# A change to a kernel

A Trainium2 kernel in raw Bass. Each change is traced through the code before it is run; then its result is given, and at the end why.

## The inputs

From the reference program:

~~~python
D_MODEL = 1024
BATCH = 1
SEQ = 256
DEPTH = 2
CHUNK = 64
Q_BLOCK = 128
EPS = 1e-6
POOL_WIDTH = D_MODEL // 4
POOL_WINDOWS = (2, 4, 8, 16)
POOL_GROUPS = len(POOL_WINDOWS)
POOL_GROUP_DIM = POOL_WIDTH // POOL_GROUPS
FOX_HEAD_DIM = 64
FOX_WIDTH = D_MODEL - POOL_WIDTH
FOX_HEADS = FOX_WIDTH // FOX_HEAD_DIM
SB_WIDTH = D_MODEL // 2
SB_HEAD_DIM = 64
SB_HEADS = SB_WIDTH // SB_HEAD_DIM
MLSTM_WIDTH = D_MODEL - SB_WIDTH
MLSTM_HEADS = 4
MLSTM_HEAD_DIM = MLSTM_WIDTH // MLSTM_HEADS
CONV_WIDTH = 4
D_FF = 7 * D_MODEL // 2
N_EXPERTS = 8
TOP_K = 2
EXPERT_ROWS = 128
EVEN_IN = POOL_WIDTH + 3 * FOX_WIDTH + FOX_HEADS
ODD_IN = 3 * SB_WIDTH + 4 * MLSTM_WIDTH + 2 * MLSTM_HEADS
kernel_name = 'hybrid_pool_fox_stickbreak_mlstm_moe_trunk'
F32 = jnp.float32
_drawn_inputs = setup_inputs
def setup_inputs(seed: int = 0) -> dict:
    key = jax.random.key(seed)
    ks = jax.random.split(key, 24)
    n_even = (DEPTH + 1) // 2
    n_odd = DEPTH // 2
    def dense(k, shape, fan_in):
        return jax.random.normal(k, shape, F32) * fan_in ** -0.5
    def gain(k, shape):
        return 1.0 + 0.1 * jax.random.normal(k, shape, F32)
    return {
        'x': jax.random.normal(ks[0], (BATCH, SEQ, D_MODEL), F32),
        'norm_mix_g': gain(ks[1], (DEPTH, D_MODEL)),
        'norm_ffn_g': gain(ks[2], (DEPTH, D_MODEL)),
        'norm_final_g': gain(ks[3], (D_MODEL,)),
        'ev_w_in': dense(ks[4], (n_even, D_MODEL, EVEN_IN), D_MODEL),
        'ev_b_forget': jax.random.uniform(ks[5], (n_even, FOX_HEADS), F32, 1.0, 6.0),
        'ev_pool_w': dense(ks[6], (n_even, POOL_GROUPS, POOL_GROUP_DIM, POOL_GROUP_DIM), POOL_GROUP_DIM),
        'ev_pool_scale': gain(ks[7], (n_even, POOL_WIDTH)),
        'ev_w_out': dense(ks[8], (n_even, D_MODEL, D_MODEL), D_MODEL),
        'ffn_w_gate': dense(ks[9], (n_even, D_MODEL, D_FF), D_MODEL),
        'ffn_w_up': dense(ks[10], (n_even, D_MODEL, D_FF), D_MODEL),
        'ffn_w_down': dense(ks[11], (n_even, D_FF, D_MODEL), D_FF),
        'od_w_in': dense(ks[12], (n_odd, D_MODEL, ODD_IN), D_MODEL),
        'od_b_igate': 0.1 * jax.random.normal(ks[13], (n_odd, MLSTM_HEADS), F32),
        'od_b_fgate': jax.random.uniform(ks[14], (n_odd, MLSTM_HEADS), F32, 3.0, 6.0),
        'od_conv_w': dense(ks[15], (n_odd, CONV_WIDTH, 2 * MLSTM_WIDTH), CONV_WIDTH),
        'od_head_norm_g': gain(ks[16], (n_odd, MLSTM_HEADS, MLSTM_HEAD_DIM)),
        'od_w_out': dense(ks[17], (n_odd, D_MODEL, D_MODEL), D_MODEL),
        'moe_w_router': dense(ks[18], (n_odd, D_MODEL, N_EXPERTS), D_MODEL),
        'moe_w_gate': dense(ks[19], (n_odd, N_EXPERTS, D_MODEL, D_FF), D_MODEL),
        'moe_w_up': dense(ks[20], (n_odd, N_EXPERTS, D_MODEL, D_FF), D_MODEL),
        'moe_w_down': dense(ks[21], (n_odd, N_EXPERTS, D_FF, D_MODEL), D_FF),
    }
def setup_inputs(seed=0):
    import zlib
    import numpy as np
    out = dict(_drawn_inputs(seed))
    spreads = {}
    factors = {'od_b_igate': 200.0}
    for name, (base, spread) in spreads.items():
        noise = np.random.default_rng([zlib.crc32(name.encode()), seed]).standard_normal(out[name].shape)
        drawn = base * np.exp(spread * noise) if base else spread * noise
        out[name] = __import__('jax').numpy.asarray(drawn.astype(out[name].dtype))
    for name, factor in factors.items():
        out[name] = (out[name] * factor).astype(out[name].dtype)
    return out
~~~

## The kernel

This version passes the check below. Parts that the changes do not touch are left out, as marked.

~~~python
from contextlib import ExitStack
import numpy as np
import concourse.bass as bass
from concourse import mybir
F32 = mybir.dt.float32
F32R = mybir.dt.float32r
I32 = mybir.dt.int32
ALU = mybir.AluOpType
ACT = mybir.ActivationFunctionType
AX = mybir.AxisListType.X
P = 128
SEQ = 256
T = SEQ // P
DM = 1024
DK = DM // P
# ... lines 16 to 18 left out
HD = 64
# ... lines 20 to 22 left out
TAPS = 4
# ... lines 24 to 26 left out
NE = 8
GRP = 32
NG = 3
SLOTS = NG * GRP
NQ = P // GRP
NOVER = (2 * SEQ) // (SLOTS + 1)
NITEM = NE + NOVER
# ... lines 34 to 43 left out
N_FFN = N_WO0 + WO_PIECES
# ... lines 45 to 48 left out
PARTS = ((0, 2048), (2048, 1536))
WIDTHS = tuple(width // NQ for _, width in PARTS)
# ... lines 51 to 103 left out
    def fill(self, name, bank, signals=1):
        self.count[bank] += 1
        self.signals[bank] += signals
        self.uses[name] = (bank, self.count[bank], self.signals[bank])
# ... lines 108 to 125 left out
FFN_ORDER = []
# ... lines 127 to 131 left out
def ends_a_fill(key):
    kind, c, h = key
# ... lines 134 to 136 left out
FFN_COUNTED = [k for k in FFN_ORDER if ends_a_fill(k) is None]
EXPERT_ORDER = [(kind, part, k) for part in range(len(PARTS)) for kind in "gu" for k in range(DK)]
# ... lines 139 to 141 left out
def piece_size(key):
    kind, part, _ = key
    return PIECE if kind == "d" else PARTS[part][1]
def ends_a_product(key):
    kind, part, k = key
# ... lines 147 to 149 left out
def ring_places():
    at, turn, places = 0, 0, []
    for key in EXPERT_ORDER:
        if at == RING:
            at, turn = 0, turn + 1
        assert at + piece_size(key) <= RING
        places.append((turn, at))
        at += piece_size(key)
# ... lines 158 to 164 left out
    before = (turn - 1) % TURNS
# ... lines 166 to 168 left out
DN = DM // NQ
# ... lines 170 to 173 left out
FIRST_ROWS = [rows for k in range(0, DK + 2, 2) for rows in ((0, k), (1, k - 2), (1, k - 1)) if 0 <= rows[1] < DK]
def plan_banks():
    banks = Banks()
# ... lines 177 to 243 left out
    for k in range(DK):
        banks.fill(("gather", 0, k), NG + k % NG)
    for k in range(DK):
        banks.fill(("gather", 1, k), 6 + k % 2)
    before = list(banks.count), list(banks.signals)
    for half in range(2):
        banks.fill(("sgt", half), 7)
    for part in range(len(PARTS)):
        for r in range(NG):
            banks.fill(("mg", part, r), r, NQ)
            banks.fill(("mu", part, r), NG + r, NQ)
# ... lines 255 to 261 stand in the diff
    uses, bank_fills_per_item, bank_signals_per_item = plan_banks()
    with ExitStack() as ctx:
        def sb(name, shape, dt=F32):
            return ctx.enter_context(nc.sbuf_tensor(name, shape, dt))
        def sem(name):
            return ctx.enter_context(nc.semaphore(name))
        bank = [ctx.enter_context(nc.psum_tensor(f"bank{b}", [P, 512], F32)) for b in range(8)]
# ... lines 269 to 276 left out
        expert_used = [sem(f"expert_used{q}") for q in range(NQ)]
        def ps(use):
            return bank[uses[use][0]][:, :]
        def filled(use, item=0):
            b, _, n = uses[use]
            return s_filled[b], n + item * bank_signals_per_item[b]
        def drained(use, item=0):
            b, n, _ = uses[use]
            return s_drained[b], n + item * bank_fills_per_item[b]
# ... lines 286 to 289 left out
        def open_bank(pe, use, item=0):
# ... lines 291 to 303 left out
        hn = sb("hn", [P, T, DM])
# ... lines 305 to 308 left out
        g_row = sb("g_row", [P, DM])
# ... lines 310 to 319 left out
        rstd = sb("rstd", [P, 5, T])
# ... lines 321 to 359 left out
        ml_h = hn[:, :, 0:512]
        ml_o = hn[:, :, 512:1024]
        xg_all, xg, m_act_t, sel, sel_q, sgt = layout(
            arena, (NE, DK, SLOTS), (DK, SLOTS), (NG, D_FF // P, GRP), (T, SLOTS), (T, NQ * SLOTS), (NG, SEQ))
        assert taken[0] <= ARENA and T * NE * SLOTS <= NG * D_FF // P * GRP
        m_silu, m_act, y_e = layout(expert_rows, (NG, 512), (NG, 512), (NG, DN))
# ... lines 366 to 371 left out
        (r_log, r_cmp, r_eq, r_rank, r_sel, r_max, r_e, r_sum, r_gate, r_pos, r_cnt, r_over, r_more, r_oc, r_pick,
         r_nth, r_prod, pos_i, gate_i, r_eidf) = layout(
            s_cols, (T, NE), (T * NE, NE), (T * NE, NE), (T, NE), (T, NE), (T, 1), (T, NE), (T, 1), (T, NE),
            (T, NE), (T, NE), (NE,), (NE,), (NE,), (NEXTRA, NE), (NEXTRA, NE), (NEXTRA * T, NE), (NITEM + 1, T),
            (NITEM + 1, T), (1 + NEXTRA,))
# ... lines 377 to 436 left out
        mh_inv = sem("mh_inv")
        mh_rstd = sem("mh_rstd")
        md_ready = sem("md_ready")
        r_in = sem("r_in")
        r_exp = sem("r_exp")
# ... lines 442 to 448 stand in the diff
            return (n + RAW_FIRST) % RAW
        def piece(buf, n, rows):
            return buf[:, raw_slot(n) if buf is raw else n % SPLITS, :].rearrange("p (k f) -> p k f", k=rows)
        def raw_landed(n):
            slot, turn = raw_slot(n), (n + RAW_FIRST) // RAW
            return raw_full[slot], 16 * (turn + (slot >= RAW_FIRST))
        def used(n):
# ... lines 456 to 464 left out
            key = FFN_ORDER[n - N_FFN]
            fill = ends_a_fill(key)
            if fill is not None:
                return filled(fill)
            return ffn_piece_used, FFN_COUNTED.index(key) + 1
        def split_done(n):
            return split_ready, n + 1
        def product(key):
            kind, part, _ = key
            return ("md", DOWN_ORDER[-1]) if kind == "d" else ("m" + kind, part, NG - 1)
        def expert_landed(j, item):
            return expert_full[j % FULLS], 16 * (j // FULLS + 1) + item * (16 * EXPERT_PIECES // FULLS)
        def wait_expert_used(eng, j, item):
            key = EXPERT_ORDER[j]
            if ends_a_product(key):
                eng.wait_ge(*filled(product(key), item))
            else:
                pieces = len(EXPERT_COUNTED) * item + EXPERT_COUNTED.index(key) + 1
                if not isinstance(item, int):
                    pieces = nc.sync.snap(pieces)
                for q in range(NQ):
# ... lines 486 to 495 left out
        class Steps:
            def __init__(self, eng, s):
                self.eng, self.s, self.n = eng, s, 0
            def mark(self, ins):
                self.n += 1
                ins.then_inc(self.s, 1)
# ... lines 502 to 504 left out
            def done(self, ins):
                self.wait(self.mark(ins))
        def job_target(job):
# ... lines 508 to 510 left out
            cols = slice(idx * SEQ, (idx + 1) * SEQ)
            if what == "a":
                return pool_a, 1.0, pairs
            if what == "v":
                return fv[:, :, cols], 1.0, pairs
            if what == "sv":
                return sv[:, :, cols], 1.0, pairs
            if what == "mo":
                return ml_o[:, :, cols], 1.0, pairs
# ... lines 520 to 527 left out
        def _(sp):
            def load(n, src):
                if n >= RAW:
                    sp.wait_ge(*split_done(n - RAW))
                sp.dma_start(piece(raw, n, src.shape[1]), src).then_inc(raw_full[raw_slot(n)], 16)
# ... lines 533 to 544 left out
            def expert_piece(wt, j):
                kind, part, k = EXPERT_ORDER[j]
                dst = ring[:, PLACES[j][1]:PLACES[j][1] + piece_size(EXPERT_ORDER[j])]
                if kind == "d":
                    first = PARTS[part][0] // P + 2 * k
                    return dst.rearrange("p (k f) -> p k f", k=2), columns(wt, 0, first, first + 2, DM)
                return dst.rearrange("p (k f) -> p k f", k=1), columns(wt, PARTS[part][0], k, k + 1, PARTS[part][1])
            def load_expert(wt, j):
                dst, src = expert_piece(wt[EXPERT_ORDER[j][0]], j)
                sp.dma_start(dst, src).then_inc(expert_full[j % FULLS], 16)
            def first_turn(expert, held_by):
                wt = {kind: expert_weights(kind, expert) for kind in "gu"}
                for j in range(FIRST_TURN):
                    wait_expert_used(sp, held_before(j), held_by)
                    load_expert(wt, j)
            def later_turns(item, expert):
                wt = {kind: expert_weights(kind, expert) for kind in "gud"}
                for j in range(FIRST_TURN, EXPERT_PIECES):
                    wait_expert_used(sp, held_before(j), item)
                    if EXPERT_ORDER[j] == ("d", 0, 0) and not isinstance(item, int):
                        sp.sem_inc(down_begun, 1)
                    load_expert(wt, j)
            for t in range(T):
                sp.dma_start(x[:, t, :], x_d[0, t * P:(t + 1) * P, :]).then_inc(x_loaded, 16)
            sp.dma_start(cst[:, :], cst_d[:, 0:C_BAND]).then_inc(cst_loaded, 16)
            for name, col, width, src_col in (("ev_w_in", S_F, FOX_H, EVEN_PIECES * SEQ),
                                              ("od_w_in", S_M, 2 * ML_H, ODD_PIECES * SEQ),
                                              ("moe_w_router", S_R, NE, 0)):
                sp.dma_start(w_small[:, :, col:col + width], columns(w[name][0], src_col, width=width)).then_inc(
# ... lines 574 to 584 left out
            for j in range(FIRST_TURN):
                if j < RAW:
                    sp.wait_ge(*split_done(N_MOE - RAW + j))
                elif j == RAW:
                    sp.wait_ge(*used(N_MOE - 1))
                load_expert(wt, j)
            for item in range(NE):
                later_turns(item, item)
                if item + 1 < NE:
                    first_turn(item + 1, item)
# ... lines 595 to 608 stand in the diff
            def transposes_of_norm(j):
                for t in range(T):
                    for i in range(4):
                        if t == 0:
                            open_bank(pe, ("norm", j, i))
                        if i % 2 == 0:
                            pe.wait_ge(hn_ready, 2 * T * j + 2 * t + i // 2 + 1)
                        for c in range(2):
                            last = nc.tensor.transpose(
                                ps(("norm", j, i))[:, (c * T + t) * P:(c * T + t + 1) * P],
                                hn[:, t, (2 * i + c) * P:(2 * i + c + 1) * P], ident)
# ... lines 620 to 625 left out
            def project(stage, n, jobs, base):
# ... lines 627 to 630 left out
                for c in range(2):
                    for k in range(DK):
                        out = ps(use)[:, c * SEQ:(c + 1) * SEQ]
                        half = slice(c * P, (c + 1) * P)
                        first, final = k == 0, k == DK - 1
                        if jobs[n][0] == "T":
                            last = mm3(out, wh[:, k, half], wl[:, k, half], ht_h[:, k, :], ht_l[:, k, :], first, final)
                        else:
                            last = mm3(out, ht_h[:, k, half], ht_l[:, k, half], wh[:, k, :], wl[:, k, :], first, final)
                last.then_inc(fill_sem(use), 1)
            def small_projection(use, col, width, j):
                rows = use + "_rows"
                open_bank(pe, rows)
                pe.wait_ge(ws_ready, 1)
                for k in range(DK):
                    if k % 2 == 0:
                        pe.wait_ge(*drained(("norm", j, k // 2)))
                    last = mm3(ps(rows)[0:width, 0:SEQ], ws_h[:, k, col:col + width], ws_l[:, k, col:col + width],
                               ht_h[:, k, :], ht_l[:, k, :], k == 0, k == DK - 1)
                last.then_inc(fill_sem(rows), 1)
# ... lines 651 to 663 left out
            def output_piece(layer, base, j, tiles=(0, 1)):
                pe.wait_ge(*split_done(base + j))
                wh, wl = piece(high, base + j, 2), piece(low, base + j, 2)
                for n in range(2 * tiles[0], 2 * tiles[-1] + 2):
                    t, cols = n // 2, slice(n % 2 * 512, n % 2 * 512 + 512)
# ... lines 669 to 671 left out
                    for k in range(2):
                        last = mm3(ps(use), mix_h[:, 2 * j + k, t * P:(t + 1) * P],
                                   mix_l[:, 2 * j + k, t * P:(t + 1) * P], wh[:, k, cols], wl[:, k, cols],
# ... lines 675 to 685 left out
            def pool_windows(g2):
                use = ("pool", g2)
                open_bank(pe, use)
                for g in range(2):
                    grp = 2 * g2 + g
                    o = ps(use)[g * HD:(g + 1) * HD, :]
                    cols = slice(grp * HD, (grp + 1) * HD)
                    mm(o[:, 0:P], pool_a[:, 0, cols], bands[:, 3 * grp, :], start=True, stop=True)
                    mm(o[:, P:2 * P], pool_a[:, 0, cols], bands[:, 3 * grp + 1, :], start=True, stop=False)
                    last = mm(o[:, P:2 * P], pool_a[:, 1, cols], bands[:, 3 * grp + 2, :], start=False, stop=True)
# ... lines 696 to 705 left out
            def fox(h):
                if h < FOX_H:
                    use = ("fox_s", h)
                    rows_h = slice((h % 2) * HD, (h % 2 + 1) * HD)
# ... lines 710 to 771 left out
            def ffn_gate_up(n, kind, c, h):
                g = 0 if kind == "g" else 1
                wh, wl = piece(high, n, DK), piece(low, n, DK)
                for j in (2 * h, 2 * h + 1):
# ... lines 776 to 778 left out
                    cols = slice((j % 2) * P, (j % 2 + 1) * P)
                    for k in range(DK):
                        if (g, c, j) == (0, 0, 0) and k % 2 == 0:
                            pe.wait_ge(*drained(("norm", 1, k // 2)))
                        last = mm3(ps(use)[:, g * SEQ:(g + 1) * SEQ], wh[:, k, cols], wl[:, k, cols], ht_h[:, k, :],
# ... lines 784 to 787 left out
            def ffn_down(n, c, h, quarters=range(4)):
                wh, wl = piece(high, n, 2), piece(low, n, 2)
                pe.wait_ge(fact_ready, 4 * c + 2 * h + 2)
                for q in quarters:
                    t, cols = q // 2, slice(q % 2 * 512, q % 2 * 512 + 512)
                    if c == 0 and h == 0:
                        open_bank(pe, ("fdown", q))
                    for k in range(2):
                        a = (c % 2) * 4 + 2 * h + k
                        last = mm3(ps(("fdown", q)), f_act_h[:, a, t * P:(t + 1) * P], f_act_l[:, a, t * P:(t + 1) * P],
                                   wh[:, k, cols], wl[:, k, cols], c == 0 and h == 0 and k == 0,
# ... lines 799 to 802 left out
            for j, key in enumerate(FFN_ORDER[:-2]):
                kind, c, h = key
                pe.wait_ge(*split_done(N_FFN + j))
                last = ffn_down(N_FFN + j, c, h) if kind == "d" else ffn_gate_up(N_FFN + j, kind, c, h)
                if key in FFN_COUNTED:
# ... lines 808 to 834 left out
            def stick_breaking(h):
                if h < SB_H:
                    use = ("sb_z", h)
                    rows_h = slice((h % 2) * HD, (h % 2 + 1) * HD)
# ... lines 839 to 925 left out
            mm(rk[:, 2 * NE:3 * NE], ones, r_sel[:, 0, :], start=True, stop=False)
            mm(rk[:, 2 * NE:3 * NE], ones, r_sel[:, 1, :], start=False, stop=True).then_inc(fill_sem("rank"), 1)
            def expert_gate_up(j, item):
                key = EXPERT_ORDER[j]
                kind, part, k = key
# ... lines 931 to 937 stand in the diff
                    if k == 0:
                        open_bank(pe, use, item)
                    for q in range(NQ):
                        ins = mm(ps(use)[q * GRP:(q + 1) * GRP, 0:width], rows[:, k, r * GRP:(r + 1) * GRP],
                                 weights[:, q, :, :], start=k == 0, stop=k == DK - 1)
                        if k == DK - 1:
                            ins.then_inc(fill_sem(use), 1)
                        elif r == NG - 1:
                            ins.then_inc(expert_used[q], 1)
            def expert_down(j, item):
                key = EXPERT_ORDER[j]
                _, part, m = key
                at = PLACES[j][1]
                first = PARTS[part][0] // P + 2 * m
                ends = ends_a_product(key)
                pe.wait_ge(*expert_landed(j, item))
                for r in DOWN_ORDER:
# ... lines 955 to 957 left out
                    for c in range(2):
                        for q in range(NQ):
                            ins = mm(ps(use)[q * GRP:(q + 1) * GRP, 0:DN], m_act_t[:, r, first + c, :],
                                     ring[:, at + c * DM + q * DN:at + c * DM + (q + 1) * DN],
                                     start=j == 4 * DK and c == 0, stop=ends and c == 1)
                            if ends and c:
                                ins.then_inc(fill_sem(use), 1)
                            elif c and r == DOWN_ORDER[-1]:
                                ins.then_inc(expert_used[q], 1)
# ... lines 967 to 974 left out
            def gather(half, k):
                use = ("gather", half, k)
                open_bank(pe, use)
                for t in range(T):
                    for part in (hn_h, hn_l):
                        last = mm(ps(use)[:, 0:GATHERED], part[:, t, k * P:(k + 1) * P],
                                  sel_all[:, t, half * GATHERED:(half + 1) * GATHERED],
                                  start=t == 0 and part is hn_h, stop=t == T - 1 and part is hn_l)
                last.then_inc(fill_sem(use), 1)
            def combine(item):
                for r in DOWN_ORDER:
                    pe.wait_ge(*drained(("md", r), item))
                for half in range(2):
                    pe.wait_ge(*drained(("sgt", half), item))
                for t in range(T):
                    for r in range(NG):
                        for q in range(NQ):
                            use = ("mc", q)
                            if t == 0 and r == 0:
                                open_bank(pe, use, item)
# ... lines 995 to 1001 stand in the diff
                    kind, part, k = key
                    if first and j < DK:
                        if k + 2 < DK:
                            gather(0, k + 2)
                        pe.wait_ge(*drained(("gather", 0, k)))
                    if kind == "d":
                        if key == ("d", 0, 0):
                            pe.wait_ge(turned_ready, 2 * NG * item + NG)
                        if key == ("d", 1, 0):
                            pe.wait_ge(turned_ready, 2 * NG * item + 2 * NG)
                        expert_down(j, item)
                    else:
# ... lines 1014 to 1020 stand in the diff
                        turned_selection(0, item)
                    if key == ("u", 0, 3):
                        turned_selection(1, item)
            def gather_extra(item):
                pe.wait_ge(over_sel_ready, item - NE + 1)
                pe.wait_ge(*drained(("md", 1), item - 1))
                for half in range(2):
                    if half:
                        pe.wait_ge(over_xg_ready, 2 * (item - NE) + half)
                    for k in range(4):
                        for t in range(T):
                            last = mm(bank[7][:, k * SLOTS:(k + 1) * SLOTS],
                                      hn[:, t, (half * 4 + k) * P:(half * 4 + k + 1) * P], sel[:, t, :],
                                      start=t == 0, stop=t == T - 1)
                    last.then_inc(over_gathered, 1)
                pe.wait_ge(over_xg_ready, 2 * (item - NE) + 2)
# ... lines 1037 to 1040 left out
            pe.wait_ge(all_sel_ready, 2 * T)
            expert_item(0, True)
            for k in range(DK):
                pe.wait_ge(*drained(("gather", 1, k)))
            for item in range(1, NE):
# ... lines 1046 to 1056 stand in the diff
            steps = Steps(act, act_step)
            def high_parts(first, count=1):
                for n in range(first, first + count):
                    make_high(act, n)
            def mix_high_part(chunk, use, scale=1.0):
                act.wait_ge(*filled(use))
                fn(mix_h[:, chunk, :], ps(use)[:, 0:SEQ], ACT.Copy, scale=scale).then_inc(mix_high, 1)
            def squares(j, added=None):
# ... lines 1065 to 1075 stand in the diff
                    act.wait_ge(inv_ready, T * j + t + 1)
                    fn(rstd[:, j, t:t + 1], inv_ms[:, j, t:t + 1], ACT.Sqrt, scale=float(DM)).then_inc(rstd_ready, 1)
            def norm_banks(j):
                for i in range(4):
                    act.wait_ge(*filled(("norm", j, i)))
# ... lines 1081 to 1199 left out
            fn(hn_h, hn[:, :, :], ACT.Copy).then_inc(hn_high, 1)
            act.wait_ge(r_in, 1)
            fn(r_e, r_e, ACT.Exp).then_inc(r_exp, 1)
            def gathered_rows(half, k):
                use = ("gather", half, k)
                act.wait_ge(*filled(use))
                fn(xg_all[:, half * FIRST_ITEMS:(half + 1) * FIRST_ITEMS, k, :],
                   ps(use)[:, 0:GATHERED].rearrange("p (i s) -> p i s", i=FIRST_ITEMS), ACT.Copy).then_inc(
                       drain_sem(use), 1)
            def gate_silu(part, item):
                for r in range(NG):
# ... lines 1211 to 1215 left out
            def expert_item(item, first=False):
                if first:
                    for half, k in FIRST_ROWS:
                        gathered_rows(half, k)
                gate_silu(0, item)
                for half in range(2):
                    use = ("sgt", half)
                    act.wait_ge(*filled(use, item))
                    rows = 2 - half
                    fn(sgt[:, 2 * half:2 * half + rows, :],
                       ps(use)[:, 0:rows * SEQ].rearrange("p (r c) -> p r c", r=rows), ACT.Copy).then_inc(
                           drain_sem(use), 1)
                gate_silu(1, item)
                for r in DOWN_ORDER:
                    use = ("md", r)
                    act.wait_ge(*filled(use, item))
                    fn(y_e[:, r, :], ps(use)[:, 0:DN], ACT.Copy).then_inc(drain_sem(use), 1)
            for item in range(NE):
# ... lines 1234 to 1244 stand in the diff
            def load_gain(j, src):
                if j:
                    pool.wait_ge(hn_ready, 2 * T * j)
                pool.dma_start(g_row[:, :], src.partition_broadcast(P)).then_inc(g_loaded, 16)
            load_gain(0, w["norm_mix_g"][0])
# ... lines 1250 to 1261 left out
            for g in range(4):
                half = slice((g % 2) * HD, (g % 2 + 1) * HD)
# ... lines 1264 to 1266 left out
            def mask_diagonals(v, mask, s):
                blocks = v.rearrange("p (b c) -> p b c", b=3)[:, 0:3:2, :]
                nc.gpsimd.tensor_tensor(blocks, blocks, mask[:, None, :].to_broadcast([P, 2, P]),
                                        ALU.mult).then_inc(s, 1)
# ... lines 1271 to 1284 left out
            load_gain(4, w["norm_final_g"])
            pool.wait_ge(hn_high, 1)
            nc.gpsimd.tensor_tensor(hn_l, hn[:, :, :], hn_h.bitcast(F32), ALU.subtract).then_inc(hn_split, 1)
        @block.vector
        def _(dve):
# ... lines 1290 to 1296 stand in the diff
                    dve.wait_ge(ssq_ready, SQUARES_BEFORE[j] + 2 * t + 2)
                    steps.done(V.tensor_scalar(inv_ms[:, j, t:t + 1], ssq[:, j, t, 0:1], ssq[:, j, t, 1:2], DM * EPS,
                                               ALU.add, ALU.add))
                V.reciprocal(inv_ms[:, j, t:t + 1], inv_ms[:, j, t:t + 1]).then_inc(inv_ready, 1)
                dve.wait_ge(rstd_ready, T * j + t + 1)
            def norm_rows(j, t):
                norm_factor(j, t)
                dve.wait_ge(g_loaded, 16 * (j + 1))
                for half in range(2):
                    cols = slice(half * 512, half * 512 + 512)
                    V.scalar_tensor_tensor(hn[:, t, cols], x[:, t, cols], rstd[:, j, t:t + 1], g_row[:, cols], ALU.mult,
                                           ALU.mult).then_inc(hn_ready, 1)
# ... lines 1309 to 1314 left out
            def copy_rows(use, width):
                rows = use + "_rows"
                dve.wait_ge(*filled(rows))
                V.tensor_copy(few_rows[0:width, :], ps(rows)[0:width, 0:SEQ]).then_inc(drain_sem(rows), 1)
            def low_parts(first, count=1):
                for n in range(first, first + count):
                    make_low(dve, n)
            def mix_low_part(chunk, use, number, scale=1.0):
                if number:
                    dve.wait_ge(mix_high, number)
                V.scalar_tensor_tensor(mix_l[:, chunk, :], ps(use)[:, 0:SEQ], scale, mix_h[:, chunk, :].bitcast(F32),
                                       ALU.mult, ALU.subtract).then_inc(drain_sem(use), 1)
            def drain_job(stage, jobs, n):
                dve.wait_ge(*filled((stage, n)))
                dst, scale, shape = job_target(jobs[n])
                V.tensor_scalar(dst, shape(ps((stage, n))), scale, None, ALU.mult).then_inc(
                    drain_sem((stage, n)), 1)
            def add_and_norm(j, added):
                for t in range(T):
                    for nh in range(2):
                        use = added + (2 * t + nh,)
                        quarter = x[:, t, nh * 512:(nh + 1) * 512]
                        dve.wait_ge(*filled(use))
                        V.tensor_tensor(quarter, quarter, ps(use), ALU.add).then_inc(drain_sem(use), 1)
# ... lines 1339 to 1354 left out
            V.tensor_tensor(fu, ps("fgate")[:, 0:T * FOX_H].rearrange("p (t h) -> p t h", t=T),
                            row_bias(b_fgate, FOX_H), ALU.add).then_inc(drain_sem("fgate"), 1)
            dve.wait_ge(*drained("fgate"))
            V.scalar_tensor_tensor(fe, fu, -1.0, fu, ALU.mult, ALU.min).then_inc(fu_ready, 1)
            dve.wait_ge(fln_ready, 1)
            steps.done(V.scalar_tensor_tensor(flf, fu, 0.0, fe, ALU.min, ALU.subtract))
            V.tensor_scalar(fnlf, flf, -1.0, None, ALU.mult).then_inc(flf_ready, 1)
# ... lines 1362 to 1364 left out
            def fox(h):
                if h < FOX_H:
# ... lines 1367 to 1369 left out
                    V.scalar_tensor_tensor(buf[:, 0:P], ps(use)[:, 0:P], fcum[:, 0, h:h + 1],
                                           cst[:, C_CM + P:C_CM + 2 * P], ALU.add, ALU.add)
                    V.scalar_tensor_tensor(buf[:, P:384], ps(use)[:, P:384], fcum[:, 1, h:h + 1],
                                           cst[:, C_CM:C_CM + 2 * P], ALU.add, ALU.add).then_inc(drain_sem(use), 1)
# ... lines 1374 to 1379 left out
                    V.tensor_scalar(buf[:, 0:P], buf[:, 0:P], finv[:, h, 0:1], None, ALU.mult)
                    V.tensor_scalar(buf[:, P:384], buf[:, P:384], finv[:, h, 1:2], None, ALU.mult).then_inc(
# ... lines 1382 to 1384 left out
            for n in range(FOX_AFTER + FOX_H + 2):
# ... lines 1386 to 1402 left out
                for g2 in range(2):
                    if h == POOL_STEP + g2 + 1:
                        dve.wait_ge(*filled(("poolmix", g2)))
                        scale = vec[:, V_POOL + g2:V_POOL + g2 + 1]
                        steps.done(V.tensor_scalar(mix_h[:, g2, :], ps(("poolmix", g2))[:, 0:SEQ], scale, None,
                                                   ALU.mult))
# ... lines 1409 to 1413 left out
            def gated_pair(c, h):
                for j in (2 * h, 2 * h + 1):
# ... lines 1416 to 1419 left out
                    V.tensor_tensor(f_v[:, j % 2, :], f_silu[:, j % 2, :], ps(use)[:, SEQ:2 * SEQ],
                                    ALU.mult).then_inc(drain_sem(use), 1)
# ... lines 1422 to 1440 left out
            V.tensor_tensor(mu, ps("mgate")[:, 0:T * 2 * ML_H].rearrange("p (t h) -> p t h", t=T),
                            row_bias(b_mgate, 2 * ML_H), ALU.add).then_inc(drain_sem("mgate"), 1)
            dve.wait_ge(*drained("mgate"))
            V.scalar_tensor_tensor(me, mu[:, :, ML_H:], -1.0, mu[:, :, ML_H:], ALU.mult, ALU.min).then_inc(mu_ready, 1)
# ... lines 1445 to 1452 left out
            def gate_rows(h):
# ... lines 1454 to 1461 left out
                V.scalar_tensor_tensor(ml_r[:, h, :], ml_r[:, h, :], -1.0, ml_f[:, 0, :], ALU.mult,
                                       ALU.min).then_inc(mr_ready, 1)
                dve.wait_ge(mr_ready, h + 1)
            def conv_chunk(k):
# ... lines 1466 to 1469 left out
                n = steps.mark(V.tensor_scalar(dst, src, tap(TAPS - 1), None, ALU.mult))
                for d in range(1, TAPS):
                    steps.wait(n)
                    ins = V.scalar_tensor_tensor(dst[:, d:], src[:, 0:SEQ - d], tap(TAPS - 1 - d), dst[:, d:],
# ... lines 1474 to 1476 left out
                    else:
                        ins.then_inc(conv_ready, 1)
            def stick_breaking(h):
                if h < SB_H:
# ... lines 1481 to 1483 left out
                    V.scalar_tensor_tensor(sb_sp[:, h % 3, :], z, 0.0, sb_l[:, h % 2, :], ALU.max,
                                           ALU.add).then_inc(sbsp_ready, 1)
# ... lines 1486 to 1514 left out
            def ml_exponent(h):
                V.tensor_scalar(ml_e[:, h % 3, 0:SEQ], ml_r[:, h, :], m_an[:, 0, h:h + 1], 0.0, ALU.add, ALU.min)
                V.tensor_scalar(ml_e[:, h % 3, SEQ:384], ml_r[:, h, P:SEQ], m_an[:, 1, h:h + 1], 0.0, ALU.add,
                                ALU.min).then_inc(me_in, 1)
            ml_exponent(0)
            for h in range(ML_H + 1):
                if h < ML_H:
# ... lines 1522 to 1526 left out
                    V.scalar_tensor_tensor(ml_w[:, h % 4, :], ml_e[:, h % 3, :], P ** -0.5, ps(use)[:, 0:384],
                                           ALU.mult, ALU.mult).then_inc(drain_sem(use), 1)
                if h:
# ... lines 1530 to 1534 left out
                    steps.done(V.scalar_tensor_tensor(m_den[:, g, :], m_den[:, g, :], -1.0, m_den[:, g, :],
                                                      ALU.mult, ALU.max))
                    steps.done(V.tensor_tensor(m_den[:, g, :], m_den[:, g, :], m_em[:, :, g], ALU.max))
                    steps.done(V.reciprocal(m_rden[:, g, :], m_den[:, g, :]))
                    for t in range(T):
                        last = V.tensor_scalar(ml_h[:, t, g * P:(g + 1) * P], o[:, t, 0:P], m_rden[:, g, t:t + 1],
                                               None, ALU.mult)
                    last.then_inc(drain_sem(use), 1)
            dve.wait_ge(mh_sq, T * ML_H)
            steps.done(V.tensor_scalar(m_inv, m_ssq, 1.0 / P, EPS, ALU.mult, ALU.add))
# ... lines 1545 to 1548 left out
            for t in range(T):
                heads = ml_h[:, t, :].rearrange("p (h d) -> p h d", h=ML_H)
                steps.done(V.tensor_tensor(heads, heads, m_rstd[:, :, t:t + 1].to_broadcast([P, ML_H, P]),
                                           ALU.mult))
                V.tensor_tensor(ml_h[:, t, :], ml_h[:, t, :], ml_o[:, t, :], ALU.mult).then_inc(md_ready, 1)
# ... lines 1554 to 1556 left out
            def one_hot(item):
                for t in range(T):
                    pos = pos_i[:, bass.ds(item, 1), t]
                    slot = cst[:, C_IOTA:C_IOTA + SLOTS].rearrange("p (r s) -> p r s", r=NG)
                    last = V.tensor_scalar(sel_q[:, t, :].rearrange("p (r q s) -> p r q s", r=NG, q=NQ),
                                           slot[:, :, None, :].to_broadcast([P, NG, NQ, GRP]), pos,
                                           gate_i[:, bass.ds(item, 1), t], ALU.is_equal, ALU.mult)
# ... lines 1564 to 1569 left out
            def one_hot_first(half):
                items = slice(half * FIRST_ITEMS, (half + 1) * FIRST_ITEMS)
# ... lines 1572 to 1583 left out
            steps.done(V.tensor_reduce(r_max, r_log, AX, ALU.max))
            V.tensor_tensor(r_e, r_log, r_max.to_broadcast([P, T, NE]), ALU.subtract).then_inc(r_in, 1)
            for t in range(T):
# ... lines 1587 to 1591 left out
                steps.done(V.tensor_tensor(eq_t, eq_t, cst[:, C_TIE:C_TIE + NE * NE].rearrange(
                    "p (a b) -> p a b", a=NE), ALU.mult))
                steps.done(V.tensor_tensor(cmp_t, cmp_t, eq_t, ALU.add))
                steps.done(V.tensor_reduce(r_rank[:, t, :], cmp_t, AX, ALU.add))
# ... lines 1596 to 1598 left out
            steps.done(V.tensor_tensor(r_e, r_e, r_sel, ALU.mult))
            steps.done(V.tensor_reduce(r_sum, r_e, AX, ALU.add))
            steps.done(V.reciprocal(r_sum, r_sum))
            steps.done(V.tensor_tensor(r_gate, r_e, r_sum.to_broadcast([P, T, NE]), ALU.mult))
            dve.wait_ge(*filled("rank"))
            V.tensor_copy(r_cnt[:, 0, :], ps("rank")[:, 2 * NE:3 * NE])
            V.tensor_tensor(r_pos, ps("rank")[:, 0:T * NE].rearrange("p (t e) -> p t e", t=T), r_sel,
                            ALU.mult).then_inc(drain_sem("rank"), 1)
            dve.wait_ge(*drained("rank"))
            steps.done(V.tensor_scalar(r_pos, r_pos, -1.0, None, ALU.add))
# ... lines 1609 to 1613 left out
            for k in range(1, DK, 2):
                use = ("gather", 0, k)
                dve.wait_ge(*filled(use))
                V.tensor_copy(xg_all[:, 0:FIRST_ITEMS, k, :],
# ... lines 1618 to 1622 left out
            steps.done(V.tensor_tensor(r_over, r_over, r_more, ALU.add))
            steps.done(V.tensor_tensor_scan(r_oc, ones[:, 0:NE], r_over, 0.0, ALU.mult, ALU.add))
            steps.done(V.tensor_scalar(r_eidf[:, 0:1], r_oc[:, NE - 1:NE], float(NE), None, ALU.add))
# ... lines 1626 to 1629 left out
            steps.done(V.scalar_tensor_tensor(r_pick, r_nth, 0.0, r_pick, ALU.is_ge, ALU.mult))
            steps.done(V.tensor_scalar(r_nth, r_nth, float(SLOTS), float(SLOTS), ALU.mult, ALU.add))
            prod = r_prod.rearrange("p (j t) e -> p j t e", t=T)
            for table, values_of in ((pos_i, r_pos), (gate_i, r_gate)):
                for t in range(T):
                    value = values_of[:, t, None, :].to_broadcast([P, NEXTRA, NE])
                    if table is pos_i:
                        steps.done(V.tensor_tensor(prod[:, :, t, :], value, r_nth, ALU.subtract))
                        value = prod[:, :, t, :]
                    last = V.tensor_tensor(prod[:, :, t, :], r_pick, value, ALU.mult)
                steps.done(last)
                steps.done(V.tensor_reduce(table[:, NE:NE + NEXTRA, :], prod, AX, ALU.add))
            steps.done(V.tensor_tensor(r_pick, r_pick, cst[:, None, C_EID:C_EID + NE].to_broadcast([P, NEXTRA, NE]),
                                       ALU.mult))
            steps.done(V.tensor_reduce(r_eidf[:, 1:1 + NEXTRA], r_pick, AX, ALU.add))
            V.tensor_copy(route_i[0:1, 0:1 + NEXTRA], r_eidf[0:1, 0:1 + NEXTRA]).then_inc(route_ready, 1)
            def gated(part, item):
                width, first = WIDTHS[part], PARTS[part][0] // P
                blocks = width // GRP
                for r in range(NG):
# ... lines 1650 to 1652 left out
                    if part:
                        dve.wait_ge(turned_ready, 2 * NG * item + r + 1)
                    V.tensor_tensor(m_act[:, r, 0:width], m_silu[:, r, 0:width], ps(use)[:, 0:width],
                                    ALU.mult).then_inc(drain_sem(use), 1)
                for r in range(NG):
                    dve.wait_ge(*drained(("mu", part, r), item))
                    V.transpose(m_act_t[:, r, first:first + blocks, :].rearrange("p b c -> p (b c)"),
                                m_act[:, r, 0:width]).then_inc(turned_ready, 1)
            def add_contributions(item):
                for q in range(NQ):
                    use = ("mc", q)
                    cols = x[:, :, q * DN:(q + 1) * DN]
                    dve.wait_ge(*filled(use, item))
                    V.tensor_tensor(cols, cols, ps(use).rearrange("p (t c) -> p t c", t=T), ALU.add).then_inc(
                        drain_sem(use), 1)
            def expert_item(item, first=False):
                if not first:
                    add_contributions(item - 1)
                    for half in range(2):
                        dve.wait_ge(*filled(("sgt", half), item - 1))
                one_hot(item)
                gated(0, item)
                gated(1, item)
            def rows_extra(item):
                one_hot_extra(item)
                for half in range(2):
                    dve.wait_ge(over_gathered, 2 * (item - NE) + half + 1)
                    V.tensor_copy(xg[:, 4 * half:4 * half + 4, :],
                                  bank[7][:, 0:4 * SLOTS].rearrange("p (k s) -> p k s", k=4)).then_inc(over_xg_ready, 1)
# ... lines 1682 to 1698 stand in the diff
def kernel(**inputs):
    import concourse.bacc as _bacc
    from concourse.bass_utils import run_bass_kernel_spmd as _run
    nc = _bacc.Bacc("TRN2", target_bir_lowering=False, num_devices=1)
    arrays, aps = {}, {}
# ... lines 1704 to 1709 left out
    out_d = nc.dram_tensor("out_trunk", (1, SEQ, DM), F32, kind="ExternalOutput").ap()
    build_trunk(nc, aps["x"], aps, cst_d, out_d)
    r = _run(nc, [arrays], core_ids=[0])
    return r.results[0]["out_trunk"]
~~~

## The check

Each version is built for the chip and then run in the instruction-level simulator with its race detector on. The run must end, and the outputs must be finite and agree with the reference within bounds. A version can fail by a data race, a semaphore race, a deadlock, NaN or inf, wrong values, a read of memory that it has not written, or a refusal by the build. The simulator fills memory that was never written with NaN and refuses most reads of bytes that still belong to an earlier tile. The race detector takes semaphore waits and drains, with what follows from them, as order. Queue order serves between TensorE's matmuls and transposes, except in the row-tile case below; on another engine it does not order a compute instruction's write after an earlier compute instruction's read, whatever the distance. It also counts as data races, when nothing orders them, two engines on one PSUM bank and 32-partition quadrant, reads included; two matmuls from different row tiles of one tiling mode into one bank and quadrant; and two Pool instructions in which different Q7 cores both read or both write the same 16 partitions, the cores being counted from each operand's start partition. A wait on an engine's compute instruction covers its earlier compute instructions. Most reads of SBUF or PSUM bytes last written under another tensor's name are refused, padding included.

## Change 1, to the kernel above

~~~diff
--- before.py
+++ after.py
@@ -255,7 +255,7 @@
     for r in range(NG):
         banks.fill(("md", r), DOWN_BANKS[r], NQ)
     for q in range(NQ):
-        banks.fill(("mc", q), NG + q)
+        banks.fill(("mc", q), NG + q, T)
     per_item = [[a - b for a, b in zip(*pair)] for pair in zip((banks.count, banks.signals), before)]
     return banks.uses, *per_item
 def build_trunk(nc, x_d, w, cst_d, out_d):
@@ -442,7 +442,7 @@
         rsel_ready = sem("rsel_ready")
         route_ready = sem("route_ready")
         sel_ready = sem("sel_ready")
-        experts_done = sem("experts_done")
+        x_final = sem("x_final")
         out_ready = sem("out_ready")
         out_done = sem("out_done")
         def raw_slot(n):
@@ -595,14 +595,19 @@
             sp.wait_ge(route_ready, 1)
             n_items = sp.value_load(route_i[0:1, 0:1], min_val=NE, max_val=NITEM)
             extra = [sp.value_load(route_i[0:1, 1 + j:2 + j], min_val=0, max_val=NE - 1) for j in range(NOVER)]
-            for over in range(NOVER):
-                with sp.If(n_items > NE + over):
-                    first_turn(extra[over], NE + over - 1)
-                    later_turns(NE + over, extra[over])
+            def extra_items(over):
+                if over < NOVER:
+                    with sp.If(n_items > NE + over):
+                        first_turn(extra[over], NE + over - 1)
+                        later_turns(NE + over, extra[over])
+                        extra_items(over + 1)
+            extra_items(0)
             for t in range(T):
-                sp.wait_ge(out_ready, t + 1)
-                sp.dma_start(out_d[0, t * P:(t + 1) * P, :], hn[:, t, :]).then_inc(out_done, 16)
-            sp.wait_ge(out_done, 16 * T)
+                for half in range(2):
+                    cols = slice(half * 512, half * 512 + 512)
+                    sp.wait_ge(out_ready, 2 * t + half + 1)
+                    sp.dma_start(out_d[0, t * P:(t + 1) * P, cols], hn[:, t, cols]).then_inc(out_done, 16)
+            sp.wait_ge(out_done, 16 * 2 * T)
         @block.tensor
         def _(pe):
             mm = nc.tensor.matmul
@@ -931,7 +936,7 @@
                 width = WIDTHS[part]
                 at = PLACES[j][1]
                 weights = ring[:, at:at + NQ * width].rearrange("p (b q i) -> p q b i", q=NQ, i=GRP)
-                rows = xg_all[:, item, :, :] if isinstance(item, int) else xg
+                rows = xg_all[:, item, :, :] if item < NE else xg
                 pe.wait_ge(*expert_landed(j, item))
                 for r in range(NG):
                     use = ("m" + kind, part, r)
@@ -995,7 +1000,7 @@
                             rows = slice(q * GRP, (q + 1) * GRP)
                             last = mm(ps(use)[:, t * DN:(t + 1) * DN], sgt[rows, r, t * P:(t + 1) * P], y_e[rows, r, :],
                                       start=r == 0, stop=r == NG - 1)
-                            if t == T - 1 and r == NG - 1:
+                            if r == NG - 1:
                                 last.then_inc(fill_sem(use), 1)
             def expert_item(item, first=False):
                 for j, key in enumerate(EXPERT_ORDER):
@@ -1014,7 +1019,7 @@
                         expert_gate_up(j, item)
                     if first and j < DK:
                         gather(1, j)
-                    if key == ("g", 0, 1) and not first:
+                    if key == ("g", 0, 1) and 0 < item < NE:
                         combine(item - 1)
                     if key == ("u", 0, 0):
                         pe.wait_ge(sel_ready, item + 1)
@@ -1046,11 +1051,15 @@
                 expert_item(item)
             pe.wait_ge(route_ready, 1)
             n_items = pe.value_load(route_i[0:1, 0:1], min_val=NE, max_val=NITEM)
-            with pe.Fori(NE, NITEM) as item:
-                with pe.If(n_items > item):
-                    gather_extra(item)
-                    expert_item(item)
-            combine(n_items - 1)
+            combine(NE - 1)
+            def extra_items(item):
+                if item < NITEM:
+                    with pe.If(n_items > item):
+                        gather_extra(item)
+                        expert_item(item)
+                        combine(item)
+                        extra_items(item + 1)
+            extra_items(NE)
         @block.scalar
         def _(act):
             fn = nc.scalar.activation
@@ -1065,11 +1074,14 @@
                 if added is not None:
                     fn(unread[:, :], inv_ms[:, j - 1, :], ACT.Sqrt)
                 for t in range(T):
-                    if added is None:
+                    if j == 0:
                         fn(hn[:, t, :], x[:, t, :], ACT.Square, accum_out=ssq[:, j, t, 0:1]).then_inc(ssq_ready, 1)
                     else:
                         for half in range(2):
-                            act.wait_ge(*drained(added + (2 * t + half,)))
+                            if added is None:
+                                act.wait_ge(x_final, 2 * t + half + 1)
+                            else:
+                                act.wait_ge(*drained(added + (2 * t + half,)))
                             cols = slice(half * 512, half * 512 + 512)
                             fn(hn[:, t, cols], x[:, t, cols], ACT.Square,
                                accum_out=ssq[:, j, t, half:half + 1]).then_inc(ssq_ready, 1)
@@ -1234,11 +1246,13 @@
                 expert_item(item, item == 0)
             act.wait_ge(route_ready, 1)
             n_items = act.value_load(route_i[0:1, 0:1], min_val=NE, max_val=NITEM)
-            with act.Fori(NE, NITEM) as item:
-                with act.If(n_items > item):
-                    expert_item(item)
+            def extra_items(item):
+                if item < NITEM:
+                    with act.If(n_items > item):
+                        expert_item(item)
+                        extra_items(item + 1)
+            extra_items(NE)
             fn(unread[:, :], inv_ms[:, 3, :], ACT.Sqrt)
-            act.wait_ge(experts_done, 1)
             squares(4)
         @block.gpsimd
         def _(pool):
@@ -1290,7 +1304,7 @@
             V = nc.vector
             steps = Steps(dve, dve_step)
             def norm_factor(j, t):
-                if j in (0, 4):
+                if j == 0:
                     dve.wait_ge(ssq_ready, SQUARES_BEFORE[j] + t + 1)
                     steps.done(V.tensor_scalar(inv_ms[:, j, t:t + 1], ssq[:, j, t, 0:1], DM * EPS, None, ALU.add))
                 else:
@@ -1682,17 +1696,33 @@
             for item in range(NE):
                 expert_item(item, item == 0)
             n_items = dve.value_load(route_i[0:1, 0:1], min_val=NE, max_val=NITEM)
-            with dve.Fori(NE, NITEM) as item:
-                with dve.If(n_items > item):
-                    rows_extra(item)
-                    expert_item(item)
-            add_contributions(n_items - 1)
-            V.memset(r_max, 0.0).then_inc(experts_done, 1)
+            def extra_items(item):
+                if item < NITEM:
+                    with dve.If(n_items > item):
+                        rows_extra(item)
+                        expert_item(item)
+                        extra_items(item + 1)
+            def last_contributions(t):
+                for q in range(NQ):
+                    use = ("mc", q)
+                    signal, n = filled(use, n_items - 1)
+                    dve.wait_ge(signal, n - (T - 1 - t))
+                    cols = x[:, t, q * DN:(q + 1) * DN]
+                    ins = V.tensor_tensor(cols, cols, ps(use)[:, t * DN:(t + 1) * DN], ALU.add)
+                    if q % 2:
+                        ins.then_inc(x_final, 1)
+            def final_rows(t):
+                norm_factor(4, t)
+                for half in range(2):
+                    cols = slice(half * 512, half * 512 + 512)
+                    V.scalar_tensor_tensor(hn[:, t, cols], x[:, t, cols], rstd[:, 4, t:t + 1], g_row[:, cols],
+                                           ALU.mult, ALU.mult).then_inc(out_ready, 1)
+            extra_items(NE)
             dve.wait_ge(g_loaded, 16 * 5)
             for t in range(T):
-                norm_factor(4, t)
-                V.scalar_tensor_tensor(hn[:, t, :], x[:, t, :], rstd[:, 4, t:t + 1], g_row[:, :], ALU.mult,
-                                       ALU.mult).then_inc(out_ready, 1)
+                last_contributions(t)
+            for t in range(T):
+                final_rows(t)
 _WEIGHTS = ["norm_mix_g", "norm_ffn_g", "norm_final_g", "ev_w_in", "ev_b_forget", "ev_pool_w", "ev_pool_scale",
             "ev_w_out", "ffn_w_gate", "ffn_w_up", "ffn_w_down", "od_w_in", "od_b_igate", "od_b_fgate", "od_conv_w",
             "od_head_norm_g", "od_w_out", "moe_w_router", "moe_w_gate", "moe_w_up", "moe_w_down"]
~~~

### Trace

1. The diff in order:
 - Plan: `("mc", q)` on banks 3 to 6 counts T = 2 signals instead of 1.
 - Semaphores: `experts_done` becomes `x_final`.
 - SP: the extra items become nested Ifs, and the output goes out in four half-row DMAs on `out_ready` 1 to 4.
 - PE: `rows` is chosen by `item < NE`, `combine` signals once per t, the in-item `combine` runs only for 0 < item < 8, `combine(7)` stands before the extras, and each extra item ends with its own `combine`.
 - ACT: `squares(4)` works by halves on `x_final`, and the extras are nested.
 - DVE: `norm_factor(4, t)` takes two partial sums, and the extras are nested. `last_contributions(t)` replaces `add_contributions(n_items - 1)`, and `final_rows` writes `hn` by halves.

2. Signal counts. NOVER = 512 // 97 = 5 and NITEM = 13. In `combine`, `if r == NG - 1: last.then_inc(fill_sem(use), 1)` fires at t = 0 and at t = 1, so two increments per q per item match `banks.fill(("mc", q), NG + q, T)`. `bank_signals_per_item` is derived from the plan, so later items shift by the same amount. `add_contributions(item)` waits for the full `n`, the second increment. Fill counts stay at one per mc, with one drain from `add_contributions`. The counts agree.

3. Does moving `combine` create a cycle? For item 3, PE runs g pieces 0 and 1, then `combine(2)`, as before. For item 7 the same happens with `combine(6)`, and `combine(7)` follows after item 7. It waits for the md drains and sgt drains of item 7, both made by ACT inside item 7. `open_bank` of mc needs the earlier fill of its bank drained; its body is left out, but the mu drains come from DVE's `gated` of item 7, before anything that needs mc of item 7. Next PE reaches `gather_extra(8)` and waits on `over_sel_ready`, which DVE produces in `rows_extra(8)`. DVE then runs `add_contributions(7)`, whose matmuls were issued earlier. For item 9, `combine(8)` precedes `gather_extra(9)` and the pattern repeats. At item 12 the recursion stops at 13. No engine waits on a later step of its own partner.

4. Could `y_e` or `sgt` be overwritten while a moved `combine` reads it? ACT rewrites `sgt` for item 8 only after `filled(("sgt", half), 8)`, and `y_e` only after md of item 8. Both PE signals come after `combine(7)` in PE order, and a wait covers earlier instructions. This closes.

5. Bank 7 in `gather_extra(8)`: it waits `drained(("md", 1), 7)`. ACT drains sgt of item 7 before any md of item 7, so that wait covers the sgt reads.

6. Operand choice: `item` is now a Python integer on PE, 0 to 12. Items 0 to 7 take `xg_all[:, item]`, and items 8 to 12 take `xg`, which `rows_extra` writes. PE waits `over_xg_ready` at 2 * (item - 8) + 2 before reading it.

7. Final squares. For j = 4 four `ssq_ready` increments follow `SQUARES_BEFORE[4]`, which counts only earlier norms. DVE waits for +2 at t = 0 and +4 at t = 1 and adds `ssq[:, 4, t, 0:1]` and `ssq[:, 4, t, 1:2]`, both written by ACT. The `x_final` increments come at q = 1 and q = 3 for each t, giving 1, 2, 3, 4. ACT waits for 1, 2, 3, 4, and each threshold covers the two column blocks of 256 that its half reads. DVE issues both `last_contributions` before `final_rows(0)`, so ACT's t = 1 waits are met.

8. ACT writes squares into `hn`, which PE reads in `gather_extra`. ACT's wait on `x_final` leads to DVE's wait on mc of the last item, which follows those gathers in PE order. DVE's write of `hn[:, t, cols]` follows `rstd_ready`, issued after ACT's squares of that t. The output DMA waits for `out_ready` 2t + half + 1, which matches the increments 1 to 4.

9. Is the early read of mc ordered against PE's remaining work on its bank? `last_contributions(0)` does `dve.wait_ge(signal, n - (T - 1 - t))`, which is n - 1 at t = 0. It then reads `ps(use)[:, 0:DN]`, columns 0 to 255 of bank 3 + q on all 128 partitions. PE's loop is t outside, then r, then q. At t = 0, r = 2, q = 0 the matmul brings bank 3 to n - 1. PE goes on with q = 1, 2, 3 and then t = 1, r = 0, q = 0, writing `ps(use)[:, t * DN:(t + 1) * DN]`, columns 256 to 511 of bank 3 on partitions 0 to 31. `open_bank` is called only at t = 0 and r = 0, so no PE wait stands between t = 0 and t = 1.

10. Can another wait order that pair? DVE has no t = 1 signal before this read, since it asks for n - 1 and the t = 1 signal makes n. PE waits for nothing from DVE after opening mc. `last_contributions` increments only `x_final`, which ACT alone waits for. DVE's read and PE's t = 1 write are therefore unordered both ways.

11. Do disjoint columns save it? Columns 0 to 255 and 256 to 511 are two 1 KiB halves of one 2 KiB bank. The Trainium skill's PSUM page says that two engines on one bank and quadrant collide even at disjoint columns, and that a different address is no protection. The quadrant is shared too: the q-th matmuls write each bank's output over whole partitions, as `ps(use)[:, ...]` has no row slice, and DVE reads all 128. The same holds on banks 4, 5 and 6.

12. Does an earlier fault outrank it? The t = 0 sums are complete at n - 1, so values would be right. `n - 1` on a register expression resembles the earlier `n_items - 1` arithmetic. The left-out `open_bank` sits only at the first matmul of each mc use, so its body cannot order the later t = 1 writes. The conflict depends on no routing outcome, since the last item always ends in this combine. The forecast is a PSUM bank race between PE's t = 1 combine matmuls and DVE's t = 0 reads.

Verdict before the run: it fails with a data race (chance of passing: 4 in 100).

### Result

The version failed with a data race.

~~~text
PsumBankConflict: PSUM bank conflict (core 0): DVE READ(bank3) and the earlier PE WRITE(bank3) both use PSUM bank 3, partitions 0-31, and nothing orders them: the earlier instruction is PE instruction #9481 and engine DVE is only synchronized with PE instructions through #9469.
Prior Instruction I-14078 :  PE Matmult out=[dt.float32@bank3_set+256:[[512, 128], [1, 256]]] in=[dt.float32@expert_rows_53_set+3584:[[4096, 32], [1, 256]], dt.float32@arena_set+11200:[[12288, 32], [1, 128]]] start_tensor_calc=False stop_tensor_calc=True tile_size=(32, 128) tile_position=(0, 0)  update:S[filled3]++1
Current Instruction I-21058 : DVE TensorTensor wait:S[filled3]>=R[DVE_tmp_21055] out=[dt.float32@x_set:[[2048, 128], [1, 256]]] in=[dt.float32@x_set:[[2048, 128], [1, 256]], dt.float32@bank3_set:[[512, 128], [1, 256]]] op=AluOpType.add 
~~~

## Trying a fix

Steps 9 to 11 found it. PE #9481, `stop_tensor_calc=True`, columns 256 onward, is bank 3's t = 1, r = 2 matmul. The DVE add waits on `filled3` only for n - 1, and #9469, twelve matmuls earlier, is the t = 0 counterpart. DVE must wait for the full n.

~~~diff
--- before.py
+++ after.py
@@ -1706,6 +1706,5 @@
                 for q in range(NQ):
                     use = ("mc", q)
-                    signal, n = filled(use, n_items - 1)
-                    dve.wait_ge(signal, n - (T - 1 - t))
+                    dve.wait_ge(*filled(use, n_items - 1))
                     cols = x[:, t, q * DN:(q + 1) * DN]
                     ins = V.tensor_tensor(cols, cols, ps(use)[:, t * DN:(t + 1) * DN], ALU.add)
~~~

The full count includes the t = 1, r = 2 matmul, PE's last write to that bank, so no DVE read meets an open one on banks 3 to 6. Both counts per use stay consistent, and no PE step waits for these reads, so no cycle arises. Row and half handoffs through `x_final` and `out_ready` remain. The remaining risk is a hidden fault in the final squares, whose `ssq` layout is left out, or in the split output. Chance of passing: 89 in 100.

The patched version passed the check.

The run confirms that waiting for the full count removes the bank 3 conflict, and the check found no second fault behind it; the patched version was not run on a chip. The patch cures the fault. It gives up DVE's t = 0 adds during PE's t = 1 matmuls, and leaves the t = 0 increment with no wait of its own. Mending `combine` and the plan instead, with t = 1 sums in separately planned banks, could keep that overlap; it is untested.

## Why change 1 failed

The deciding rule, in the stated check and on the Trainium skill's PSUM page, is that two engines may not use one bank and 32-partition quadrant unordered, even at disjoint columns. The kernel before the change was protected by the full wait in `add_contributions(n_items - 1)`.

A chip is exposed too: the PSUM page reports a collision error and mostly wrong data for colliding readers. A chip was not run.

The trace in hindsight. Step 9 decided it, by finding the n - 1 wait with t = 1 writes outstanding; steps 10 and 11 ruled out another order and the column defence.

Step 9 is false in "on partitions 0 to 31": those are the input rows of `sgt` and `y_e` for q = 0. The output spans 128 partitions, as step 11 and the message's `[512, 128]` have it.

Step 12 is false for a chip in "so values would be right": the t = 0 sums are complete, but colliding reads mostly return wrong data.

Step 3 rested on the left-out `open_bank`, and step 7 on the left-out `SQUARES_BEFORE`. The patched version retains the moved `combine`, the nested Ifs and the halved output, and it passed, so those doubts are settled for the check.

To carry over. When a completion signal is split so that a reader can start on part of a PSUM bank, check whether the writer still has writes due in that bank and quadrant that nothing orders after the read. Disjoint columns do not separate two engines there.
